# A change to a kernel

A Trainium2 kernel in Tile for eight cores. Each change is traced through the code before it is run; then its result is given, and at the end why.

## The inputs

From the reference program:

~~~python
D_MODEL = 1024
BATCH = 1
SEQ = 128
DEPTH = 1
DEC_BATCH = 1
DEC_SEQ = 512
PAST_LEN = 256
GRID_W = 64
POS_BASE = 10000.0
EPS = 1e-6
HG_HEADS = 4
HG_DK = 128
HG_DV = 128
HG_WIDTH = HG_HEADS * HG_DV
HG_CHUNK = 16
SG_GROUPS = 4
SG_WIDTH = 512
SG_GROUP_DIM = SG_WIDTH // SG_GROUPS
SG_CHUNK = 128
POOL_WINDOWS = (2, 4, 8, 16)
POOL_WIDTH = 512
POOL_GROUP_DIM = POOL_WIDTH // len(POOL_WINDOWS)
N_BRANCH = 3
IN_COLS = 5 * HG_WIDTH + 2 * SG_WIDTH + POOL_WIDTH + N_BRANCH * D_MODEL
D_FF = 2816
CONV_WIDTH = 3
N_MOD = 6
kernel_name = "hybrid_hgrn2_sgmlp_pool_diffusion_step"
_drawn_inputs = setup_float32
def setup_float32(seed: int = 0) -> dict:
    key = jax.random.key(0)
    ks = jax.random.split(key, 32)
    f32 = jnp.float32
    nrm = lambda k, shape, s: jax.random.normal(k, shape, f32) * s
    D = D_MODEL
    return {
        'x_prompt': nrm(ks[0], (BATCH, SEQ, D), 1.0),
        'x_sample': nrm(ks[1], (DEC_BATCH, DEC_SEQ, D), 1.0),
        'c': nrm(ks[2], (DEC_BATCH, D), 1.0),
        'state_hgrn': nrm(ks[3], (DEC_BATCH, DEPTH, 2, HG_HEADS, HG_DK, HG_DV), 0.5),
        'c_ctx': nrm(ks[4], (D,), 1.0),
        'norm_mix': 1.0 + nrm(ks[5], (DEPTH, D), 0.05),
        'norm_ffn': 1.0 + nrm(ks[6], (DEPTH, D), 0.05),
        'w_ada': nrm(ks[7], (DEPTH, D, N_MOD * D), 0.5 * D ** -0.5),
        'b_ada': nrm(ks[8], (DEPTH, N_MOD * D), 0.02),
        'w_in': nrm(ks[9], (DEPTH, D, IN_COLS), D ** -0.5),
        'lb_logits': nrm(ks[10], (DEPTH, 2, HG_WIDTH), 0.5),
        'hg_norm': 1.0 + nrm(ks[11], (DEPTH, HG_DV), 0.05),
        'w_branch_hg': nrm(ks[12], (DEPTH, HG_WIDTH, D), HG_WIDTH ** -0.5),
        'w_branch_sg': nrm(ks[13], (DEPTH, SG_WIDTH, D), SG_WIDTH ** -0.5),
        'w_branch_pool': nrm(ks[14], (DEPTH, POOL_WIDTH, D), POOL_WIDTH ** -0.5),
        'w_out': nrm(ks[15], (DEPTH, D, D), D ** -0.5),
        'sg_norm': 1.0 + nrm(ks[16], (DEPTH, SG_WIDTH), 0.05),
        'sg_w': nrm(ks[17], (DEPTH, SG_GROUPS, SG_CHUNK, SG_CHUNK), SG_CHUNK ** -0.5),
        'sg_b': 1.0 + nrm(ks[18], (DEPTH, SG_GROUPS, SG_CHUNK), 0.1),
        'pool_w': nrm(ks[19], (DEPTH, len(POOL_WINDOWS), POOL_GROUP_DIM, POOL_GROUP_DIM), POOL_GROUP_DIM ** -0.5),
        'pool_scale': 1.0 + nrm(ks[20], (DEPTH, POOL_WIDTH), 0.1),
        'ffn_up': nrm(ks[21], (DEPTH, D, 2 * D_FF), D ** -0.5),
        'ffn_conv_w': nrm(ks[22], (DEPTH, CONV_WIDTH, 2 * D_FF), CONV_WIDTH ** -0.5),
        'ffn_conv_b': nrm(ks[23], (DEPTH, 2 * D_FF), 0.02),
        'ffn_down': nrm(ks[24], (DEPTH, D_FF, D), D_FF ** -0.5),
        'final_norm': 1.0 + nrm(ks[25], (D,), 0.05),
    }
def setup_float32(seed=0):
    import zlib
    import numpy as np
    out = dict(_drawn_inputs(seed))
    spreads = {}
    factors = {'state_hgrn': 25.202,
     'norm_ffn': 4.078,
     'hg_norm': 8.0,
     'sg_norm': 8.0,
     'sg_b': 5.271,
     'pool_scale': 4.014,
     'ffn_conv_b': 8.0}
    for name, (base, spread) in spreads.items():
        noise = np.random.default_rng([zlib.crc32(name.encode()), seed]).standard_normal(out[name].shape)
        drawn = base * np.exp(spread * noise) if base else spread * noise
        out[name] = __import__('jax').numpy.asarray(drawn.astype(out[name].dtype))
    for name, factor in factors.items():
        out[name] = (out[name] * factor).astype(out[name].dtype)
    return out
def setup_inputs():
    return {k: jnp.asarray(v).astype(jnp.bfloat16) for k, v in setup_float32(0).items()}
~~~

## The kernel

This version passes the check below. Parts that the changes do not touch are left out, as marked.

~~~python
import numpy as np
import ml_dtypes
import concourse.bass as bass
from concourse import mybir
F32 = mybir.dt.float32
BF = mybir.dt.bfloat16
U16 = mybir.dt.uint16
I32 = mybir.dt.int32
AF = mybir.ActivationFunctionType
ALU = mybir.AluOpType
G8 = [list(range(8))]
D = 1024
EPS = 1e-6
NLEV = 7
def input_shard_spec():
    return {}
def _consts():
    bf = ml_dtypes.bfloat16
    t = np.arange(128)
    s_, t_ = np.meshgrid(t, t, indexing="ij")
    T = np.zeros((NLEV + 2, 128, 128), np.float32)
    M = np.zeros((6, 128, 32), np.uint16)
    for lv in range(NLEV):
        B = 128 >> lv
        m = (t_ // B) * B + B // 2 - 1
        right = (t_ % B) >= B // 2
        T[lv] = np.where(right, (s_ > m) & (s_ <= t_), (s_ > t_) & (s_ <= m))
    T[NLEV] = s_ <= t_
    T[NLEV + 1] = s_ > t_
    u, v = np.meshgrid(np.arange(32), np.arange(32), indexing="ij")
    for n, B in enumerate((32, 16, 8, 4, 2)):
        M[n] = np.tile((u // B == v // B) & (u % B < B // 2) & (v % B >= B // 2), (4, 1))
    M[5] = np.tile(u == v, (4, 1))
# ... lines 34 to 44 left out
        def full(n):
            a = np.zeros((n, n), np.float32)
            for q in range(n):
                lo, hi = max(q - w // 2, 0), min(q + w // 2, n)
                a[lo:hi, q] = 1.0 / (hi - lo)
                a[q, q] -= 1.0
            return a
# ... lines 52 to 60 left out
        per.append(np.concatenate(cols, axis=1))
    return np.stack(per).astype(np.uint16), pos
def kernel(tc, ins, outs):
# ... lines 64 to 68 left out
    sp = nc.sync.partition_id()
# ... lines 70 to 72 left out
    V, A, P, T = nc.vector, nc.scalar, nc.gpsimd, nc.tensor
    NT, NM = (NLEV + 2) * 128, 6 * 32
    SET6 = "natural_log_exp_and_others"
    def dep(a, b, sync=False):
        tc.add_manual_dep(a.ins, b.ins.name, mybir.DependencyInfo(
            mybir.DependencyClass.Sync if sync else mybir.DependencyClass.NoSync, mybir.DependencyReason.DATA),
            reason="order")
    last = {}
    def load(out, in_, after=None, eng=None):
        eng = eng or nc.sync
        i = eng.dma_start(out=out, in_=in_)
        if id(eng) in last:
            dep(i, last[id(eng)])
        last[id(eng)] = i
        if after is not None:
            dep(i, after, True)
        return i
    import contextlib
    st = contextlib.ExitStack()
    with st:
        cp = st.enter_context(tc.sbuf_pool(name="const", bufs=1))
        wp = st.enter_context(tc.sbuf_pool(name="wts", bufs=1))
        wk = st.enter_context(tc.sbuf_pool(name="work", bufs=1))
        swb = contextlib.ExitStack()
        wb = swb.enter_context(tc.sbuf_pool(name="wbr", bufs=1))
        sq_st = contextlib.ExitStack()
        p0 = sq_st.enter_context(tc.sbuf_pool(name="p0", bufs=1))
        xo = p0.tile([80, D], BF, name="xo")
        pos_t = p0.tile([80, D], BF, name="pos_t")
        rowsA = cp.tile([16, 128], BF, name="rowsA")
        idt = cp.tile([128, 128], BF, name="idt")
        load(xo[0:64, :], ins["x_sample"][0].rearrange("(j r i) d -> r j i d", j=4, r=8)[
            bass.ds(sp, 1), :, :, :].rearrange("a j i d -> (a j) i d"))
        load(xo[64:80, :], ins["x_prompt"][0][bass.ds(sp * 16, 16), :])
        load(pos_t[:], c_pos[bass.ds(sp, 1), :, :].rearrange("a p f -> p (a f)"))
        load(rowsA[0:8, :], ins["c_ctx"].rearrange("(a b) -> a b", b=128), eng=nc.scalar)
        load(rowsA[8:16, :], ins["c"][0].rearrange("(a b) -> a b", b=128), eng=nc.scalar)
        load(idt[:], c_id[:, :], eng=nc.scalar)
        pre6 = A.preload_act_table_set(SET6)
        dep(pre6, last[id(nc.scalar)])
        wada_v = ins["w_ada"][0].rearrange("(k p) c -> p k c", p=128)
        wadaA = wb.tile([128, 8, 256], BF, name="wadaA")
        load(wadaA[:], wada_v[:, :, bass.ds(sp * 256, 256)])
        badaA = cp.tile([1, 256], BF, name="badaA")
        load(badaA[:], ins["b_ada"][:, bass.ds(sp * 256, 256)])
        rows = cp.tile([64, 128], BF, name="rows")
        RO = {}
# ... lines 120 to 126 left out
        NR = r0
        win = ins["w_in"][0].rearrange("(k p) c -> p k c", p=128)
        wf = wb.tile([128, 8, 128], BF, name="wf")
        wq = wb.tile([128, 8, 128], BF, name="wq")
        wi = wb.tile([128, 8, 320], BF, name="wi")
        wg = wb.tile([128, 8, 512], BF, name="wg")
        hs = sp // 2
        ds_ = sp % 2
        load(wf[:], win[:, :, bass.ds(hs * 128 + ds_ * 512 + 512, 128)])
        CA = cp.tile([128, NT + NM + 128 + 768], U16, name="CA")
        Tt = CA[:, 0:NT].bitcast(BF).rearrange("p (l f) -> p l f", f=128)
        Mt = CA[:, NT:NT + NM].rearrange("p (l f) -> p l f", f=32)
        causal = CA[:, NT + NM:NT + NM + 128].bitcast(BF)
        bandt = CA[:, NT + NM + 128:].bitcast(BF).rearrange("p (l f) -> p l f", f=128)
        load(wq[:], win[:, :, bass.ds(hs * 128, 128)])
        load(wi[:, :, 0:128], win[:, :, bass.ds(hs * 128 + 1536, 128)])
        ones = cp.tile([128, 128], BF, name="ones")
        V.memset(ones[:], 1.0)
        eps = cp.tile([128, 1], F32, name="eps")
        V.memset(eps[:], EPS)
        def gather(src, dst, pat="R p f -> S p R f"):
            with tc.collective(replica_groups=G8, shared_outs=[dst], sems=1) as cc:
                inc = cc.remote_dma_broadcast_einops(dst, src, remote_sem=cc.sems[0], repeat=pat)
                cc.wait_inc(cc.sems[0], inc, acquire=[dst])
        def a2a(src, dst, pat="R p S f -> S p R f"):
            with tc.collective(replica_groups=G8, shared_outs=[dst], sems=1) as cc:
                inc = cc.remote_dma_broadcast_einops(dst, src, remote_sem=cc.sems[0], rearrange=pat)
                cc.wait_inc(cc.sems[0], inc, acquire=[dst])
        def bc(ap, n):
            return ap.unsqueeze(2).to_broadcast([ap.shape[0], ap.shape[1], n])
        vec = cp.tile([128, 64], F32, name="vec")
        hT_own = None
        xT = wk.tile([128, 8, 80], F32, name="xT")
        hT = wk.tile([128, 8, 640], BF, name="hT", tag="hT")
        cw = cp.tile([128, 6, 4], F32, name="cw")
        wsT = cp.tile([128, 128], BF, name="wsT")
        bcol = cp.tile([128, 1], F32, name="bcol")
        modA = wk.tile([128, 2, 8, 2], F32, name="modA")
        modB = wk.tile([128, 4, 8, 2], F32, name="modB")
        sc = wk.tile([128, 8, 2], BF, name="sc")
        A1 = wk.tile([128, 8, 2], F32, name="A1")
        xf = wk.tile([80, D], BF, name="xf")
        xgr = [p0.tile([128, 8, 328 - 8 * h], BF, name=f"xg{h}") for h in range(2)]
        xgs = [t[:, :, 0:320].rearrange("p r (k t) -> p r k t", k=4) for t in xgr]
        xhTs = [wk.tile([128, 328 - 8 * h], BF, name=f"xhT{h}") for h in range(2)]
        with tc.psum_pool(name="ps0", bufs=1) as ps0:
            pr = ps0.tile([128, 16], BF, name="pr")
            wt0 = ps0.tile([128, 512], F32, name="wt0")
            T.matmul(wt0[:, 0:64], lhsT=ones[:], rhs=ones[:, bass.ds(tpid % 2 * 64, 64)], start=True, stop=True)
            T.transpose(pr[:], rowsA[:], idt[:16, :16])
            vc = wk.tile([128, 16], F32, name="vc")
            ivc = V.tensor_copy(vc[:], pr[:])
            ec = wk.tile([128, 16], F32, name="ec")
            i0 = A.activation(ec[:], vc[:], AF.Exp, scale=-1.0)
            dep(i0, pre6)
            V.tensor_scalar(ec[:], ec[:], float(2.0 ** 60), None, op0=ALU.min)
            A.activation(ec[:], ec[:], AF.Ln, bias=1.0)
            iec = A.activation(ec[:], ec[:], AF.Exp, scale=-1.0)
            isc = V.tensor_tensor(sc[:], vc[:].rearrange("p (s k) -> p k s", s=2),
                            ec[:].rearrange("p (s k) -> p k s", s=2), op=ALU.mult)
            ixf = V.tensor_tensor(xf[:], xo[:], pos_t[:], op=ALU.add)
            dep(ixf, isc)
            sq = p0.tile([80, D], BF, name="sq")
            ss = wk.tile([80, 1], F32, name="ss")
            i0 = A.activation(sq[:], xf[:], AF.Square, accum_out=ss[:])
            dep(i0, iec)
            A.activation(ss[:], ss[:], AF.Ln, scale=1.0 / D, bias=eps[:80, :])
            A.activation(ss[:], ss[:], AF.Exp, scale=-0.5)
            xh = p0.tile([80, D], BF, name="xh")
            pm = ps0.tile([128, 2, 2], F32, name="pm")
            for m in range(2):
                for k in range(8):
                    T.matmul(pm[:, m, :], lhsT=wadaA[:, k, m * 128:m * 128 + 128], rhs=sc[:, k, :], start=k == 0, stop=False)
                T.matmul(pm[:, m, :], lhsT=badaA[:, m * 128:m * 128 + 128], rhs=ones[0:1, 0:2], start=False, stop=True)
            pmf = pm[:].rearrange("p m s -> p (m s)")
            V.tensor_copy(xhTs[0][:, 320:324], pmf)
            V.tensor_tensor(xhTs[0][:, 324:328], pmf, xhTs[0][:, 320:324], op=ALU.subtract)
            for h in range(2):
                V.tensor_scalar(xh[:, h * 512:h * 512 + 512], xf[:, h * 512:h * 512 + 512], ss[:], None, op0=ALU.mult)
                px = ps0.tile([128, 4, 80], BF, name=f"px{h}")
                for k in range(4):
                    ipx = T.transpose(px[:, k, :], xh[:, (h * 4 + k) * 128:(h * 4 + k + 1) * 128], idt[:80, :80])
                ixh = V.tensor_copy(xhTs[h][:, 0:320], px[:].rearrange("p k t -> p (k t)"))
                gather(xhTs[h][:], xgr[h][:])
            pv = ps0.tile([128, 64], BF, name="pv")
            i_ = T.transpose(pv[:, :NR], rows[:NR, :], idt[:NR, :NR])
            dep(i_, ipx)
            for _ in range(7):
                i_ = T.matmul(wt0[:], lhsT=idt[:], rhs=wadaA[:, 0:2, :].rearrange("p a c -> p (a c)"), start=True, stop=True)
                dep(i_, ipx)
            prev = i_
            ivec = V.tensor_copy(vec[:, :NR], pv[:, :NR])
            dep(ivec, ixh)
            V.tensor_tensor(modA[:].rearrange("p t (r f) s -> p (t r) (f s)", r=4), xgr[0][:, :, 320:324], xgr[0][:, :, 324:328], op=ALU.add)
            V.scalar_tensor_tensor(A1[:], modA[:, 1], 1.0, bc(vec[:, RO["nmix"]:RO["nmix"] + 8], 2), op0=ALU.add, op1=ALU.mult)
            mods_i = []
            for k in range(8):
                xg = xgs[k // 4]
                mod_i = V.tensor_scalar(hT[:, k, 0:512].rearrange("p (j r i) -> p r j i", j=4, r=8),
                                        xg[:, :, k % 4, 0:64].rearrange("p r (j i) -> p r j i", j=4),
                                        A1[:, k, 1:2], modA[:, 0, k, 1:2], op0=ALU.mult, op1=ALU.add)
                mods_i.append(mod_i)
                A.activation(hT[:, k, 512:640].rearrange("p (r i) -> p r i", r=8), xg[:, :, k % 4, 64:80],
                             AF.Identity, scale=A1[:, k, 0:1], bias=modA[:, 0, k, 0:1])
            load(CA[:, 0:NT + NM + 128], c_all[bass.ds(sp, 1), :, 0:NT + NM + 128].rearrange("a p f -> p (a f)"), after=mods_i[1])
            for k_, off in enumerate((2560, 3072, 3584)):
                load(wi[:, :, 128 + 64 * k_:192 + 64 * k_], win[:, :, bass.ds(sp * 64 + off, 64)])
            s0 = cp.tile([128, 128], BF, name="s0")
            load(s0[:], ins["state_hgrn"].rearrange("b l e h k v -> (b l e h) k v")[
                bass.ds(ds_ * 4 + hs, 1), :, :].rearrange("a k v -> k (a v)"))
            load(CA[:, NT + NM + 128:], c_all[bass.ds(sp, 1), :, NT + NM + 128:].rearrange("a p f -> p (a f)"))
            load(wg[:, :, 384:512], win[:, :, bass.ds(hs * 128 + 2048, 128)])
            for gi in (2, 0, 1):
                load(wg[:, :, gi * 128:gi * 128 + 128], win[:, :, bass.ds(sp * 128 + 4096 + gi * 1024, 128)])
            wadaB = wb.tile([128, 8, 512], BF, name="wadaB")
            sgw = cp.tile([128, 128], BF, name="sgw")
            load(sgw[:], ins["sg_w"][0][bass.ds(hs, 1), :, :].rearrange("a t s -> t (a s)"))
            rows2 = cp.tile([1, 128], BF, name="rows2")
            load(rows2[:], ins["sg_b"][0][bass.ds(hs, 1), :])
            vgain = cp.tile([128, 64], BF, name="vgain")
            load(vgain[:], ins["sg_norm"][0][bass.ds(sp * 64, 64)].partition_broadcast(128))
            crows = cp.tile([4, 704], BF, name="crows")
            cwv = ins["ffn_conv_w"][0].rearrange("w (a c) -> w a c", a=2)
            load(crows[0:3, :].rearrange("w (a c) -> w a c", a=2), cwv[:, :, bass.ds(sp * 352, 352)])
            load(crows[3:4, :].rearrange("w (a c) -> w a c", a=2),
                 ins["ffn_conv_b"].rearrange("w (a c) -> w a c", a=2)[:, :, bass.ds(sp * 352, 352)])
        sq_st.close()
        s2 = contextlib.ExitStack()
        p2 = s2.enter_context(tc.sbuf_pool(name="p2", bufs=1, reuse_waits="tile"))
        o_snd = wk.tile([128, 8, 80], BF, name="o_snd")
        o_rcv = wk.tile([128, 8, 80], BF, name="o_rcv")
        sg_snd = wk.tile([64, 8, 80], BF, name="sg_snd")
        sg_rcv = wk.tile([64, 8, 80], BF, name="sg_rcv")
        pz_snd = wk.tile([128, 8, 128], BF, name="pz_snd")
        pz_rcv = wk.tile([128, 8, 128], BF, name="pz_rcv")
        P.memset(pz_snd[64:128, :, 48:128], 0.0)
        g_snd = wk.tile([128, 3, 8, 80], BF, name="g_snd")
        thg = wk.tile([128, 3, 8, 80], BF, name="thg")
        hgate = wk.tile([128, 4, 80], F32, name="hgate")
        merged = wk.tile([128, 8, 80], BF, name="merged")
        A2 = wk.tile([128, 8, 2], F32, name="A2")
        wsg = wb.tile([64, 8, D], BF, name="wsg")
        wpl = wb.tile([64, 8, 128], BF, name="wpl")
        wbp = wb.tile([128, 4, D], BF, name="wbp")
        wbh = wb.tile([128, 4, D], BF, name="wbh")
        wo = wb.tile([128, 8, D], BF, name="wo")
        wu = wp.tile([128, 8, 2, 352], BF, name="wu")
        wd = wp.tile([128, 3, D], BF, name="wd")
        with tc.psum_pool(name="psX", bufs=1) as psX, tc.psum_pool(name="psB", bufs=2) as psB:
            zf = psX.tile([128, 5, 128], F32, name="zf", tag="x")
            zqs = psB.tile([128, 512], F32, name="zqs", tag="w")
            zqp = psB.tile([128, 128], F32, name="zqp", tag="w")
# ... lines 279 to 290 left out
            eq = p2.tile([128, 640], F32, name="eq")
# ... lines 292 to 294 left out
            e = p2.tile([128, 5, 128], F32, name="e")
# ... lines 296 to 299 left out
            L = p2.tile([128, 5, 128], F32, name="L")
            A.activation(L[:], e[:], AF.Ln, bias=1.0)
            Lb = p2.tile([128, 5, 128], BF, name="Lb")
            iLb = V.tensor_copy(Lb[:], L[:])
            f = p2.tile([128, 5, 128], F32, name="f")
            A.activation(f[:], L[:], AF.Exp, scale=-1.0)
            ktok = p2.tile([128, 5, 128], BF, name="ktok")
            V.tensor_tensor(ktok[:], e[:], f[:], op=ALU.mult)
            A.activation(eq[:], eq[:], AF.Exp, scale=-1.0)
            PM = p2.tile([128, 2, 640], BF, name="PM")
            q1 = vp % 2
            def slot(e_, lo, hi):
                return PM[:, bass.ds(e_, 1), lo:hi].rearrange("p a t -> p (a t)")
            for src, lo, hi in ((zqs, 0, 512), (zqp, 512, 640)):
                V.scalar_tensor_tensor(slot(1 - q1, lo, hi), src[:], float(128 ** -0.5), eq[:, lo:hi], op0=ALU.mult, op1=ALU.mult)
            pk = psB.tile([128, 5, 128], BF, name="pk", tag="w")
# ... lines 316 to 318 left out
            Eall = p2.tile([128, NLEV + 1, 640], BF, name="Eall")
            Ev = []
            for l0, l1 in ((0, 4), (4, 8)):
                Dp = psB.tile([128, 4, 128], F32, name="Dp", tag="d")
# ... lines 323 to 328 left out
            Wc = p2.tile([128, 5, 32], BF, name="Wc")
            V.memset(Wc[:], 0.0)
            def blocks(dst, g0, g1):
                for j in range(5):
                    for b in range(4):
                        c0 = j * 128 + b * 32
                        T.matmul(dst[b * 32:b * 32 + 32, j, :], lhsT=g0[:, c0:c0 + 32], rhs=g1[:, c0:c0 + 32], start=True, stop=True)
            X = psX.tile([128, 5, 128], F32, name="X", tag="x")
            for lv in range(NLEV):
                B = 128 >> lv
                Dp = psB.tile([128, 4, 128], F32, name="Dp", tag="d")
                for j in range(4):
                    T.matmul(Dp[:, j, :], lhsT=Lb[:, j, :], rhs=Tt[:, lv, :], start=True, stop=True)
                E = Eall[:, lv, :]
# ... lines 343 to 353 left out
                else:
                    W = psB.tile([128, 5, 32], F32, name="W", tag="w")
                    blocks(W, Gt, Gt)
                    V.copy_predicated(Wc[:], Mt[:, lv - 2, :].unsqueeze(1).to_broadcast([128, 5, 32]), W[:])
                if lv == 1:
                    Dp = psB.tile([128, 4, 128], F32, name="Dp", tag="d")
                    for j in range(4):
                        T.matmul(Dp[:, j, :], lhsT=Tt[:, NLEV + 1, :], rhs=Lb[:, j, :], start=True, stop=True)
                    kend = p2.tile([128, 5, 128], BF, name="kend")
                    A.activation(Eall[:, NLEV, 0:512], Dp[:].rearrange("p j t -> p (j t)"), AF.Exp, scale=-1.0)
                    V.tensor_tensor(kend[:].rearrange("p j t -> p (j t)"), Eall[:, NLEV, :], ktok[:].rearrange("p j t -> p (j t)"), op=ALU.mult)
                    pdc = psB.tile([128, 5, 2], F32, name="pdc", tag="w")
                    for j in range(5):
                        T.matmul(pdc[:, j, :], lhsT=Lb[:, j, :], rhs=ones[:, 0:2], start=True, stop=True)
                    dec = p2.tile([128, 10], F32, name="dec")
                    A.activation(dec[:], pdc[:].rearrange("p j s -> p (j s)"), AF.Exp, scale=-1.0)
                if lv == 4:
                    Dp = psB.tile([128, 4, 128], F32, name="Dp", tag="d")
                    for j in range(4):
                        T.matmul(Dp[:, j, :], lhsT=Lb[:, j, :], rhs=Tt[:, NLEV, :], start=True, stop=True)
                    qpre = p2.tile([128, 4, 128], BF, name="qpre")
                    A.activation(qpre[:], Dp[:], AF.Exp, scale=-1.0)
                    V.tensor_tensor(qpre[:].rearrange("p j t -> p (j t)"), qpre[:].rearrange("p j t -> p (j t)"), slot(1 - q1, 0, 512), op=ALU.mult)
                if lv == 2:
                    W = psB.tile([128, 5, 32], F32, name="W", tag="w")
                    blocks(W, PM[:, 0, :], PM[:, 1, :])
                    V.copy_predicated(Wc[:], Mt[:, 5, :].unsqueeze(1).to_broadcast([128, 5, 32]), W[:])
                    Ssb = p2.tile([128, 5, 128], BF, name="Ssb")
# ... lines 382 to 393 left out
            itok = p2.tile([128, 5, 128], BF, name="itok")
            ztok = p2.tile([128, 5, 192], BF, name="ztok")
            for j0, j1 in ((0, 4), (4, 5)):
                zi = psB.tile([128, 4, 128], F32, name="zi", tag="f")
# ... lines 398 to 401 left out
            for j0, j1 in ((0, 2), (2, 4), (4, 5)):
                zi = psB.tile([128, 2, 192], F32, name="zu", tag="f")
# ... lines 404 to 407 left out
            U = psB.tile([128, 4, 128], F32, name="U", tag="d")
            for j in range(4):
                T.matmul(U[:, j, :], lhsT=kend[:, j, :], rhs=itok[:, j, :], start=True, stop=True)
            Up = psB.tile([128, 128], F32, name="Up", tag="w")
            iU = T.matmul(Up[:], lhsT=kend[:, 4, :], rhs=itok[:, 4, :], start=True, stop=True)
            Sall = p2.tile([128, 4, 128], F32, name="Sall")
            tp = [q1 * 3, q1 + 1, 2 - q1, q1 * (-3) + 3]
            def dsl(t, e_):
                return t[:, bass.ds(e_, 1), :].rearrange("p a v -> p (a v)")
# ... lines 417 to 421 left out
            Sb = p2.tile([128, 4, 128], BF, name="Sb")
            V.tensor_copy(Sb[:], Sall[:])
            oT = psX.tile([128, 5, 128], F32, name="oT", tag="x")
# ... lines 425 to 429 left out
            sfin = wk.tile([128, 128], BF, name="sfin")
            V.tensor_copy(sfin[:], Up[:])
            uv = p2.tile([128, 5, 128], BF, name="uv")
# ... lines 433 to 435 left out
            vsq = p2.tile([128, 5, 64], F32, name="vsq")
            V.tensor_tensor(vsq[:], uv[:, :, 64:128], uv[:, :, 64:128], op=ALU.mult)
            vss = p2.tile([128, 5], F32, name="vss")
            ivss = V.tensor_reduce(vss[:], vsq[:], axis=mybir.AxisListType.X, op=ALU.add)
            vssa = p2.tile([128, 8, 5], F32, name="vssa")
            gather(vss[:], vssa[:])
            a2a(o_snd[:], o_rcv[:])
            pws = psB.tile([128, 128], BF, name="pws", tag="w")
            T.transpose(pws[:], sgw[:], idt[:])
            V.tensor_copy(wsT[:], pws[:])
            pb = psB.tile([128, 2], F32, name="pb", tag="w")
            T.matmul(pb[:], lhsT=rows2[:], rhs=ones[0:1, 0:2], start=True, stop=True)
            V.tensor_copy(bcol[:], pb[:, 0:1])
            ppl = psX.tile([64, 5, 128], F32, name="ppl", tag="x")
# ... lines 450 to 458 left out
            px2 = psB.tile([128, 8, 80], BF, name="px2", tag="w")
# ... lines 460 to 465 left out
            zg_ = psB.tile([128, 384], F32, name="zg_", tag="f")
# ... lines 467 to 470 left out
            tg = p2.tile([128, 384], F32, name="tg")
# ... lines 472 to 477 left out
            osum = wk.tile([128, 4, 80], F32, name="osum")
            ov = o_rcv[:].rearrange("p (h e) t -> p h e t", e=2)
            iosum = V.tensor_tensor(osum[:], ov[:, :, 0, :], ov[:, :, 1, :], op=ALU.add)
            osq = p2.tile([128, 4, 80], BF, name="osq")
            iosq = V.tensor_tensor(osq[:], osum[:], osum[:], op=ALU.mult)
            def spatial():
                vr = p2.tile([128, 5], F32, name="vr")
                sp_o["vr"] = V.tensor_reduce(vr[:], vssa[:].rearrange("p r j -> p j r"), axis=mybir.AxisListType.X, op=ALU.add)
                va = p2.tile([128, 5], F32, name="va")
                vb = p2.tile([128, 5], F32, name="vb")
# ... lines 488 to 495 left out
                vn = p2.tile([128, 5, 64], BF, name="vn")
# ... lines 497 to 499 left out
                pmx = psB.tile([128, 320], F32, name="pmx", tag="w")
                sp_o["pmx"] = T.matmul(pmx[:], lhsT=wsT[:], rhs=vn[:].rearrange("p j c -> p (j c)"), start=True, stop=True)
                osg = p2.tile([128, 5, 64], BF, name="osg")
                V.scalar_tensor_tensor(osg[:], pmx[:].rearrange("p (j c) -> p j c", j=5), bcol[:], uv[:, :, 0:64], op0=ALU.add, op1=ALU.mult)
                psg = psB.tile([64, 5, 128], BF, name="psg", tag="w")
# ... lines 505 to 509 left out
            ors = wk.tile([128, 320], F32, name="ors")
            hgh = wk.tile([128, 1], F32, name="hgh")
# ... lines 512 to 515 left out
            og = wk.tile([128, 4, 80], F32, name="og")
            for a, b, c_ in ((0, 32, zr[:, :, 0, 0:32]), (32, 64, zr[:, :, 1, 0:32]), (64, 80, zr[:, :, 0, 32:48])):
                iog.append(V.scalar_tensor_tensor(og[:, :, a:b], c_, hg_, osum[:, :, a:b], op0=ALU.mult, op1=ALU.mult))
            pp1 = psB.tile([128, 4, 80], F32, name="pp1", tag="w")
# ... lines 520 to 523 left out
            pss = psB.tile([128, 320], F32, name="pss", tag="w")
            ipss = T.matmul(pss[:], lhsT=ones[:], rhs=osq[:].rearrange("p h t -> p (h t)"), start=True, stop=True)
            dep(ipss, ipp)
            pool_o = wk.tile([128, 4, 80], BF, name="pool_o")
# ... lines 528 to 530 left out
            for n_, m in enumerate((2, 0, 1)):
                zs = psB.tile([128, 512], F32, name="zs", tag="d")
                zp = psB.tile([128, 128], F32, name="zp", tag="f")
# ... lines 534 to 555 left out
            on = wk.tile([128, 4, 80], BF, name="on")
            ion = V.tensor_tensor(on[:].rearrange("p h t -> p (h t)"), og[:].rearrange("p h t -> p (h t)"), ors[:], op=ALU.mult)
            badaB = cp.tile([1, 512], BF, name="badaB")
# ... lines 559 to 566 left out
        s3 = contextlib.ExitStack()
        p3 = s3.enter_context(tc.sbuf_pool(name="p3", bufs=1, reuse_waits="tile"))
        GW = ((0, 33), (32, 80))
        x1c = [wk.tile([128, 8, hi - lo], F32, name=f"x1{n}") for n, (lo, hi) in enumerate(GW)]
        h2c = [wk.tile([128, 8, hi - lo], BF, name=f"h2o{n}") for n, (lo, hi) in enumerate(GW)]
        h2g = [wk.tile([128, 8, 8, hi - lo], BF, name=f"h2g{n}") for n, (lo, hi) in enumerate(GW)]
        with tc.psum_pool(name="psC", bufs=2, reuse_waits="tile") as psC:
            macc = p3.tile([128, 2, 320], BF, name="macc")
            pe_b = [None]
            def branch(gi, kt, lhs, rhs):
                pb_ = psC.tile([128, 2, 512], F32, name="pb_", tag="big", bufs=3)
                for b in range(2):
                    for m in range(4):
                        for k in range(kt):
                            M_ = b * 4 + m
                            pe_b[0] = T.matmul(pb_[:, b, m * 80:(m + 1) * 80], lhsT=lhs(k, M_), rhs=rhs(k), start=k == 0, stop=k == kt - 1)
                th = thg[:, gi].rearrange("p (b m) t -> p b (m t)", b=2)
                return pb_[:, :, 0:320], th
            pmB = psC.tile([128, 4, 2], F32, name="pmB", tag="s")
# ... lines 586 to 589 left out
            modB_own = wk.tile([128, 8], F32, name="modB_own")
            imb = V.tensor_copy(modB_own[:], pmB[:].rearrange("p m s -> p (m s)"))
            gather(modB_own[:], modB[:].rearrange("p t (r f) s -> p (t r) (f s)", r=2))
            mt = p3.tile([128, 2, 320], BF, name="mt")
# ... lines 594 to 608 left out
            for q in range(2):
                for a in range(2):
                    load(wu[:, q * 4:q * 4 + 4, a, :], wuv[:, q * 4:q * 4 + 4, a, bass.ds(sp * 352, 352)], after=imrg)
            V.tensor_scalar(modB[:, 0], modB[:, 0], 0.5, None, op0=ALU.mult)
            V.scalar_tensor_tensor(A2[:], modB[:, 2], 1.0, bc(vec[:, RO["nffn"]:RO["nffn"] + 8], 2), op0=ALU.add, op1=ALU.mult)
            pc = psC.tile([128, 6, 4], BF, name="pc", tag="s")
            for a in range(2):
                for m in range(3):
                    w = 128 if m < 2 else 96
                    i_ = T.transpose(pc[:w, a * 3 + m, :], crows[:, a * 352 + m * 128:a * 352 + m * 128 + w], idt[:4, :4])
                    dep(i_, pe_b[0])
            for a in range(2):
                A.activation(cw[:, a * 3:a * 3 + 2, :], pc[:, a * 3:a * 3 + 2, :], AF.Copy)
                A.activation(cw[:96, a * 3 + 2, :], pc[:96, a * 3 + 2, :], AF.Copy)
            wt1 = psC.tile([128, 2, 512], F32, name="wt1", tag="big", bufs=3)
            for _ in range(3):
                i_ = T.matmul(wt1[:, 0, :], lhsT=idt[:], rhs=wbp[:, 0, 0:512], start=True, stop=True)
                dep(i_, pe_b[0])
                wlast = i_
            xadd, laststat = [], None
            po = [psC.tile([128, 4, 80], F32, name=f"po{b}", tag="s") for b in range(2)]
            for kh in range(2):
                for M_ in range(8):
                    for k in range(kh * 4, kh * 4 + 4):
                        i_ = T.matmul(po[M_ // 4][:, M_ % 4, :], lhsT=wo[:, k, M_ * 128:(M_ + 1) * 128],
                                      rhs=merged[:, k, :], start=k == 0 and M_ % 4 == 0, stop=k == 7 and M_ % 4 == 3)
                        dep(i_, wlast)
                        wlast = i_
            for n, (lo, hi) in enumerate(GW):
                x1, h2o, w = x1c[n], h2c[n], hi - lo
                parts = [(lo, min(hi, 64), 1)] + ([(64, hi, 0)] if hi > 64 else [])
                sq_ = p3.tile([128, 8, w], BF, name=f"sqa{n}")
                xn = p3.tile([128, 8, w], F32, name=f"xn{n}")
                for b in range(2):
                    B4 = slice(b * 4, b * 4 + 4)
                    for l_, h_, s in parts:
                        i_ = V.tensor_tensor(x1[:, B4, l_ - lo:h_ - lo], po[b][:, :, l_:h_],
                                             bc(modB[:, 0, B4, s], h_ - l_), op=ALU.mult)
                        if xadd:
                            dep(i_, xadd[-1])
                    xadd.append(V.tensor_tensor(x1[:, B4, :], x1[:, B4, :], xT[:, B4, lo:hi], op=ALU.add))
                    A.activation(sq_[:, B4, :], x1[:, B4, :], AF.Square)
                    for l_, h_, s in parts:
                        i_ = V.tensor_tensor(xn[:, B4, l_ - lo:h_ - lo], x1[:, B4, l_ - lo:h_ - lo], bc(A2[:, B4, s], h_ - l_), op=ALU.mult)
                    if n == 0:
                        xadd.append(i_)
                p_ = psC.tile([128, w], F32, name=f"pa{n}", tag="big", bufs=3)
                for k in range(8):
                    if n == 1 and k in (0, 4):
                        for _ in range(2 + k // 2):
                            i_ = T.matmul(wt1[:, 0, 0:256], lhsT=idt[:], rhs=wbp[:, 0, 0:256], start=True, stop=True)
                            dep(i_, laststat)
                            laststat = i_
                    i_ = T.matmul(p_[:], lhsT=ones[:], rhs=sq_[:, k, :], start=k == 0, stop=k == 7)
                    if laststat is not None:
                        dep(i_, laststat)
                    laststat = i_
                r_ = p3.tile([128, w], F32, name=f"ra{n}")
                i_ = A.activation(r_[:], p_[:], AF.Ln, scale=1.0 / D, bias=eps[:])
                dep(i_, pre6)
                lastexp = A.activation(r_[:], r_[:], AF.Exp, scale=-0.5)
                V.tensor_tensor(xn[:], xn[:], r_[:].unsqueeze(1).to_broadcast([128, 8, w]), op=ALU.mult)
                for l_, h_, s in parts:
                    V.tensor_tensor(h2o[:, :, l_ - lo:h_ - lo], xn[:, :, l_ - lo:h_ - lo], bc(modB[:, 1, :, s], h_ - l_), op=ALU.add)
                gather(h2o[:].rearrange("p k t -> p (k t)"), h2g[n][:].rearrange("p r k t -> p r (k t)"))
        sall = wk.tile([128, 8, 128], BF, name="sall")
        gather(sfin[:], sall[:])
        s3.close()
        swb.close()
        lt = st.enter_context(tc.sbuf_pool(name="late", bufs=1, reuse_waits="tile"))
        UW, UL = (257, 259, 129), (256, 258, 128)
        CW = (32, 32, 16)
        h2n = [lt.tile([128, 8, UW[n]], BF, name=f"h2n{n}") for n in range(3)]
        P.memset(h2n[1][:, :, 130:131], 0.0)
        first, nats = {}, {}
        def natural(n):
            ga = h2g[0][:].rearrange("p r k t -> p k r t")
# ... lines 686 to 701 left out
        xhi = [lt.tile([128, 8, w], BF, name=f"xhi{n}") for n, w in enumerate(CW)]
        xlo = [lt.tile([128, 8, w], BF, name=f"xlo{n}") for n, w in enumerate(CW)]
# ... lines 704 to 712 left out
        acts = [[lt.tile([128, UL[n]], BF, name=f"act{n}{m}") for m in range(3)] for n in range(3)]
        y_snd = [lt.tile([128, 8, 8, w], BF, name=f"ysnd{n}") for n, w in enumerate(CW)]
        y_rcv = [lt.tile([128, 8, 8, w], BF, name=f"yrcv{n}") for n, w in enumerate(CW)]
        fos = [lt.tile([w, D], BF, name=f"fo{n}") for n, w in enumerate(CW)]
        falls = [lt.tile([w, 8, D], BF, name=f"fall{n}") for n, w in enumerate(CW)]
        with tc.psum_pool(name="psD", bufs=2, reuse_waits="tile") as psD:
            pe_prev = [None]
            def pe(i):
                dep(i, pe_prev[0])
                pe_prev[0] = i
                return i
            cvs, us, cvi = {}, {}, {}
            def up(n, ma=((0, 0), (0, 1), (1, 0), (1, 1), (2, 0), (2, 1)), conv_=True):
                for m, a in ma:
                    w = 128 if m < 2 else 96
                    U = psD.tile([128, UW[n]], F32, name="U", tag=f"u{a}")
# ... lines 729 to 741 left out
            def conv(n, ma):
                L_ = UL[n]
                for m, a in ma:
                    w = 128 if m < 2 else 96
                    U = us[n, m, a]
                    ci = a * 3 + m
                    cv = lt.tile([128, L_], F32, name=f"cv{a}{n}", bufs=2)
                    cb = lt.tile([128, L_], BF if a else F32, name=f"cb{a}{n}", bufs=2)
# ... lines 750 to 763 left out
                    sl = lt.tile([128, L_], BF, name=f"sl{n}", bufs=2)
# ... lines 765 to 767 left out
            def down(n, mid=None):
                for M_ in range(8):
                    y = psD.tile([128, 256], F32, name="y", tag="y", bufs=4)
                    for k in range(3):
                        w = 128 if k < 2 else 96
                        lw = wd[:w, k, M_ * 128:(M_ + 1) * 128]
                        if n == 1:
                            a_ = acts[1][k][:w, :]
                            rhs = bass.AP(a_.tensor, a_.offset, [list(a_.ap[0]), [130, 2], [1, 128]])
                            pe(T.matmul(y[:].rearrange("p (b t) -> p b t", b=2), lhsT=lw, rhs=rhs, start=k == 0, stop=k == 2))
                        else:
                            pe(T.matmul(y[:], lhsT=lw, rhs=acts[n][k][:w, :], start=k == 0, stop=k == 2))
                    for jn, (j0, j1, s) in enumerate(((0, 2, 1),) if n == 0 else ((0, 1, 1), (1, 2, 0))):
                        g = modB[:, 3, M_, s:s + 1]
# ... lines 782 to 785 left out
                        else:
                            evac[n, 0, M_] = i_ = V.tensor_scalar(o_, i_, g, None, op0=ALU.mult)
                    if mid is not None and M_ == 2:
                        mid()
                a2a(y_snd[n][:].rearrange("p r m t -> p r (m t)"), y_rcv[n][:].rearrange("p r m t -> p r (m t)"))
            def down_last(k0, k1):
                for k in range(k0, k1):
                    w = 128 if k < 2 else 96
                    for M_ in range(8):
                        pe(T.matmul(yl[YB[M_]][:, M_ - YO[YB[M_]], :], lhsT=wd[:w, k, M_ * 128:(M_ + 1) * 128], rhs=acts[2][k][:w, :],
                                    start=k == 0 and M_ in YO, stop=k == 2 and M_ in (3, 4, 7)))
                if k1 == 3:
                    for M_ in range(5, 8):
                        ievl = A.activation(y_snd[2][:, :, M_, :], yl[2][:, M_ - 5, :].rearrange("p (r i) -> p r i", r=8), AF.Copy, scale=modB[:, 3, M_, 1:2])
                    evac[2] = V.tensor_tensor(y_snd[2][:, :, 0:4, :].rearrange("p r m i -> p m r i"),
                                              yl[0][:].rearrange("p m (r i) -> p m r i", r=8),
                                              modB[:, 3, 0:4, 1:2].unsqueeze(3).to_broadcast([128, 4, 8, 16]), op=ALU.mult)
                    V.tensor_scalar(y_snd[2][:, :, 4, :], yl[1][:, 0, :].rearrange("p (r i) -> p r i", r=8), modB[:, 3, 4, 1:2], None, op0=ALU.mult)
                    evac["l"] = ievl
                    a2a(y_snd[2][:].rearrange("p r m t -> p r (m t)"), y_rcv[2][:].rearrange("p r m t -> p r (m t)"))
            def total(n):
                y2 = psD.tile([128, 8, CW[n]], F32, name=f"y2{n}", tag="y", bufs=4)
                y2f = y2[:].rearrange("p m t -> p (m t)")
                pe(T.matmul(y2f, lhsT=idt[:], rhs=xhi[n][:].rearrange("p m t -> p (m t)"), start=True, stop=False))
                pe(T.matmul(y2f, lhsT=idt[:], rhs=xlo[n][:].rearrange("p m t -> p (m t)"), start=False, stop=False))
                for r in range(8):
                    pe(T.matmul(y2f, lhsT=idt[:], rhs=y_rcv[n][:, r].rearrange("p m t -> p (m t)"), start=False, stop=r == 7))
                return y2
            o1 = outs[1][0].rearrange("(j r i) d -> j i r d", j=4, r=8)
            fx, rs = {}, {}
            def start(n):
                w = CW[n]
                x2 = total(n)
                xb2 = lt.tile([128, 8, w], BF, name=f"xb2{n}")
                i_ = V.tensor_tensor(xb2[:], x2[:], bc(vec[:, RO["fin"]:RO["fin"] + 8], w), op=ALU.mult)
                first["x20" if n == 0 else f"xb{n}"] = i_
                sq_ = lt.tile([128, 8, w], BF, name=f"sqf{n}")
                first[f"sq{n}"] = A.activation(sq_[:], x2[:], AF.Square)
                fx[n] = (sq_, xb2)
            def final(n):
                w = CW[n]
                sq_, xb2 = fx[n]
                p_ = psD.tile([w, 1], F32, name=f"pq{n}", tag="y", bufs=4)
                for k in range(8):
                    pe(T.matmul(p_[:], lhsT=sq_[:, k, :], rhs=ones[:, 0:1], start=k == 0, stop=k == 7))
                r3 = lt.tile([w, 1], F32, name=f"r3{n}")
                if n == 0:
                    va = lt.tile([w, 1], F32, name="va3")
                    vb = lt.tile([w, 1], F32, name="vb3")
                    V.tensor_scalar(r3[:], p_[:], 1.0 / D, EPS, op0=ALU.mult, op1=ALU.add)
                    V.tensor_scalar(va[:].bitcast(I32), r3[:].bitcast(I32), 1, None, op0=ALU.arith_shift_right)
                    P.tensor_scalar(va[:].bitcast(I32), va[:].bitcast(I32), -1, 0x5F3759DF, op0=ALU.mult, op1=ALU.add)
                    for _ in range(2):
                        P.tensor_tensor(vb[:], va[:], va[:], op=ALU.mult)
                        P.tensor_tensor(vb[:], vb[:], r3[:], op=ALU.mult)
                        P.tensor_scalar(vb[:], vb[:], -0.5, 1.5, op0=ALU.mult, op1=ALU.add)
                        P.tensor_tensor(va[:], va[:], vb[:], op=ALU.mult)
                    r3 = va
                else:
                    i_ = A.activation(r3[:], p_[:], AF.Ln, scale=1.0 / D, bias=eps[:w])
                    dep(i_, pre6)
                    A.activation(r3[:], r3[:], AF.Exp, scale=-0.5)
                rs[n] = r3
            def scale(n):
                w = CW[n]
                xb2, r3 = fx[n][1], rs[n]
                pfs = [psD.tile([w, 512], BF, name=f"pf{n}{h}", tag=f"u{h}" if n else "y", bufs=2 if n else 4)[:] for h in range(2)]
                for k in range(8):
                    pe(T.transpose(pfs[k // 4][:, (k % 4) * 128:(k % 4) * 128 + 128], xb2[:, k, :], idt[:]))
                first["fo", n] = A.activation(fos[n][:, 0:512], pfs[0], AF.Copy, scale=r3[:])
                V.tensor_scalar(fos[n][:, 512:1024], pfs[1], r3[:], None, op0=ALU.mult)
            def send(n):
                gather(fos[n][:], falls[n][:])
                if n == 0:
                    pass
                elif n == 1:
                    nc.sync.dma_start(out=o1[2], in_=falls[1][0:16, :, :])
                    nc.scalar.dma_start(out=outs[0][0].rearrange("(r i) d -> i r d", r=8), in_=falls[1][16:32, :, :])
                else:
                    nc.sync.dma_start(out=o1[3], in_=falls[2][:, :, :])
# ... lines 866 to 868 left out
            wtile = psD.tile([128, 512], F32, name="wtile", tag="y", bufs=4)
            for _ in range(2):
                warm = T.matmul(wtile[:], lhsT=idt[:], rhs=wu[:, 0].rearrange("p a c -> p (a c)")[:, 0:512], start=True, stop=True)
                dep(warm, laststat)
                pe_prev[0] = warm
# ... lines 874 to 876 left out
            up(0)
            load(wd[:, 0:2, :], ins["ffn_down"][0][bass.ds(sp * 352, 256), :].rearrange("(k p) d -> p k d", p=128), after=convs[0])
            load(wd[0:96, 2, :], ins["ffn_down"][0][bass.ds(sp * 352 + 256, 96), :])
            for e_ in range(2):
                load(outs[2][0, 0, e_].rearrange("h k v -> k h v"), sall[:].rearrange("k (h e) v -> k e h v", e=2)[:, e_])
            up(1, ((0, 0), (0, 1), (1, 0)), False)
            conv(1, ((0, 0),))
            down(0)
            conv(1, ((0, 1), (1, 0)))
            dep(cvi[1, 0, 1], evac[0, 1, 5])
            dep(first[1, 0, 1], evac[0, 0, 6])
            up(1, ((1, 1), (2, 0), (2, 1)))
            start(0)
            up(2, ((0, 0), (0, 1)), False)
            down(1, lambda: final(0))
            scale(0)
            dep(first["fo", 0], evac[1, 1, 7])
            send(0)
            conv(2, ((0, 0), (0, 1)))
            dep(cvi[2, 0, 0], evac[1, 1, 4])
            dep(first[2, 0, 0], evac[1, 0, 4])
            up(2, ((1, 0), (1, 1), (2, 0), (2, 1)))
            start(1)
            pre6 = A.preload_act_table_set(SET6)
            for i_ in silus:
                dep(pre6, i_)
            dep(pre6, first["sq1"])
            yl = [psD.tile([128, 4, 128], F32, name=f"yl{b}", tag=f"u{b % 2}") for b in range(3)]
            YO, YB = (0, 4, 5), (0, 0, 0, 0, 1, 2, 2, 2)
            down_last(0, 3)
            for j in range(2):
                i_ = nc.sync.dma_start(out=o1[j], in_=falls[0][j * 16:j * 16 + 16, :, :])
                dep(i_, evac["l"], True)
            wt2 = psD.tile([128, 256], F32, name="wt2", tag="y", bufs=4)
            final(1)
            scale(1)
            send(1)
            for _ in range(2):
                pe(T.matmul(wt2[:], lhsT=idt[:], rhs=wu[:, 0].rearrange("p a c -> p (a c)")[:, 0:256], start=True, stop=True))
            start(2)
            final(2)
            scale(2)
            send(2)
            for q in ((0, 0, 1), (0, 1, 0), (0, 1, 1), (0, 2, 0)):
                dep(first[q], nats[1])
            dep(evac[1, 0, 2], first["x20"])
~~~

## The check

Each version is built for the chip and then run in the instruction-level simulator with its race detector on. The run must end, and the outputs must be finite and agree with the reference within bounds. A version can fail by a data race, a semaphore race, a deadlock, NaN or inf, wrong values, a read of memory that it has not written, or a refusal by the build. The simulator fills memory that was never written with NaN and refuses most reads of bytes that still belong to an earlier tile. Tile gives a tile its slot at its first write; tiles of one tag take their slots in the order in which the code first writes them, while other ready work may be reordered; a deadlock over slots is found when the kernel is built.

## Change 1, to the kernel above

~~~diff
--- before.py
+++ after.py
@@ -112,7 +112,8 @@
         dep(pre6, last[id(nc.scalar)])
         wada_v = ins["w_ada"][0].rearrange("(k p) c -> p k c", p=128)
         wadaA = wb.tile([128, 8, 256], BF, name="wadaA")
-        load(wadaA[:], wada_v[:, :, bass.ds(sp * 256, 256)])
+        for h in range(2):
+            load(wadaA[:, h * 4:h * 4 + 4, :], wada_v[:, h * 4:h * 4 + 4, bass.ds(sp * 256, 256)])
         badaA = cp.tile([1, 256], BF, name="badaA")
         load(badaA[:], ins["b_ada"][:, bass.ds(sp * 256, 256)])
         rows = cp.tile([64, 128], BF, name="rows")
@@ -139,7 +140,6 @@
         causal = CA[:, NT + NM:NT + NM + 128].bitcast(BF)
         bandt = CA[:, NT + NM + 128:].bitcast(BF).rearrange("p (l f) -> p l f", f=128)
         load(wq[:], win[:, :, bass.ds(hs * 128, 128)])
-        load(wi[:, :, 0:128], win[:, :, bass.ds(hs * 128 + 1536, 128)])
         ones = cp.tile([128, 128], BF, name="ones")
         V.memset(ones[:], 1.0)
         eps = cp.tile([128, 1], F32, name="eps")
@@ -184,30 +184,43 @@
             iec = A.activation(ec[:], ec[:], AF.Exp, scale=-1.0)
             isc = V.tensor_tensor(sc[:], vc[:].rearrange("p (s k) -> p k s", s=2),
                             ec[:].rearrange("p (s k) -> p k s", s=2), op=ALU.mult)
-            ixf = V.tensor_tensor(xf[:], xo[:], pos_t[:], op=ALU.add)
-            dep(ixf, isc)
             sq = p0.tile([80, D], BF, name="sq")
-            ss = wk.tile([80, 1], F32, name="ss")
-            i0 = A.activation(sq[:], xf[:], AF.Square, accum_out=ss[:])
-            dep(i0, iec)
-            A.activation(ss[:], ss[:], AF.Ln, scale=1.0 / D, bias=eps[:80, :])
-            A.activation(ss[:], ss[:], AF.Exp, scale=-0.5)
+            ss = wk.tile([80, 2], F32, name="ss")
+            for h in range(2):
+                ixf = V.tensor_tensor(xf[:, h * 512:h * 512 + 512], xo[:, h * 512:h * 512 + 512], pos_t[:, h * 512:h * 512 + 512], op=ALU.add)
+                if h:
+                    dep(isc, ixf)
+            i0 = A.activation(sq[:, 0:512], xf[:, 0:512], AF.Square, accum_out=ss[:, 0:1])
+            V.scalar_tensor_tensor(sq[:, 512:1024], xf[:, 512:1024], 1.0 / D, xf[:, 512:1024], op0=ALU.mult, op1=ALU.mult, accum_out=ss[:, 1:2])
+            V.tensor_scalar(ss[:, 1:2], ss[:, 1:2], EPS, None, op0=ALU.add)
+            A.activation(ss[:, 0:1], ss[:, 0:1], AF.Ln, scale=1.0 / D, bias=ss[:, 1:2])
+            A.activation(ss[:, 0:1], ss[:, 0:1], AF.Exp, scale=-0.5)
             xh = p0.tile([80, D], BF, name="xh")
             pm = ps0.tile([128, 2, 2], F32, name="pm")
+            ipm0 = []
+            for kh in range(2):
+                for m in range(2):
+                    for k in range(kh * 4, kh * 4 + 4):
+                        i_ = T.matmul(pm[:, m, :], lhsT=wadaA[:, k, m * 128:m * 128 + 128], rhs=sc[:, k, :], start=k == 0 and m == 0, stop=False)
+                        if kh:
+                            ipm0.append(i_)
             for m in range(2):
-                for k in range(8):
-                    T.matmul(pm[:, m, :], lhsT=wadaA[:, k, m * 128:m * 128 + 128], rhs=sc[:, k, :], start=k == 0, stop=False)
-                T.matmul(pm[:, m, :], lhsT=badaA[:, m * 128:m * 128 + 128], rhs=ones[0:1, 0:2], start=False, stop=True)
+                T.matmul(pm[:, m, :], lhsT=badaA[:, m * 128:m * 128 + 128], rhs=ones[0:1, 0:2], start=False, stop=m == 1)
             pmf = pm[:].rearrange("p m s -> p (m s)")
-            V.tensor_copy(xhTs[0][:, 320:324], pmf)
-            V.tensor_tensor(xhTs[0][:, 324:328], pmf, xhTs[0][:, 320:324], op=ALU.subtract)
             for h in range(2):
-                V.tensor_scalar(xh[:, h * 512:h * 512 + 512], xf[:, h * 512:h * 512 + 512], ss[:], None, op0=ALU.mult)
+                V.tensor_scalar(xh[:, h * 512:h * 512 + 512], xf[:, h * 512:h * 512 + 512], ss[:, 0:1], None, op0=ALU.mult)
                 px = ps0.tile([128, 4, 80], BF, name=f"px{h}")
                 for k in range(4):
                     ipx = T.transpose(px[:, k, :], xh[:, (h * 4 + k) * 128:(h * 4 + k + 1) * 128], idt[:80, :80])
                 ixh = V.tensor_copy(xhTs[h][:, 0:320], px[:].rearrange("p k t -> p (k t)"))
+                if h == 0:
+                    for i_ in ipm0:
+                        dep(i_, ipx)
+                    i_ = V.tensor_copy(xhTs[0][:, 320:324], pmf)
+                    V.tensor_tensor(xhTs[0][:, 324:328], pmf, xhTs[0][:, 320:324], op=ALU.subtract)
+                    dep(i_, ixh)
                 gather(xhTs[h][:], xgr[h][:])
+            load(wi[:, :, 0:128], win[:, :, bass.ds(hs * 128 + 1536, 128)], after=ixh)
             pv = ps0.tile([128, 64], BF, name="pv")
             i_ = T.transpose(pv[:, :NR], rows[:NR, :], idt[:NR, :NR])
             dep(i_, ipx)
@@ -650,8 +663,6 @@
                     A.activation(sq_[:, B4, :], x1[:, B4, :], AF.Square)
                     for l_, h_, s in parts:
                         i_ = V.tensor_tensor(xn[:, B4, l_ - lo:h_ - lo], x1[:, B4, l_ - lo:h_ - lo], bc(A2[:, B4, s], h_ - l_), op=ALU.mult)
-                    if n == 0:
-                        xadd.append(i_)
                 p_ = psC.tile([128, w], F32, name=f"pa{n}", tag="big", bufs=3)
                 for k in range(8):
                     if n == 1 and k in (0, 4):
@@ -821,6 +832,8 @@
                 first["x20" if n == 0 else f"xb{n}"] = i_
                 sq_ = lt.tile([128, 8, w], BF, name=f"sqf{n}")
                 first[f"sq{n}"] = A.activation(sq_[:], x2[:], AF.Square)
+                if n:
+                    dep(i_, first[f"sq{n}"])
                 fx[n] = (sq_, xb2)
             def final(n):
                 w = CW[n]
@@ -907,12 +920,12 @@
             for j in range(2):
                 i_ = nc.sync.dma_start(out=o1[j], in_=falls[0][j * 16:j * 16 + 16, :, :])
                 dep(i_, evac["l"], True)
-            wt2 = psD.tile([128, 256], F32, name="wt2", tag="y", bufs=4)
+            wt2 = psD.tile([128, 512], F32, name="wt2", tag="y", bufs=4)
             final(1)
             scale(1)
             send(1)
-            for _ in range(2):
-                pe(T.matmul(wt2[:], lhsT=idt[:], rhs=wu[:, 0].rearrange("p a c -> p (a c)")[:, 0:256], start=True, stop=True))
+            for _ in range(4):
+                pe(T.matmul(wt2[:], lhsT=idt[:], rhs=wu[:, 0].rearrange("p a c -> p (a c)")[:, 0:512], start=True, stop=True))
             start(2)
             final(2)
             scale(2)
~~~

### Trace

1. The hunks, in order.
   - The `wadaA` load becomes two, for k 0:4 and 4:8.
   - The load of `wi[:, :, 0:128]` moves behind the second `ixh`, with `after=ixh`.
   - `xf` is added in halves, and the order with `isc` is turned round. `ss` grows to [80, 2], its second column filled by VectorE.
   - The `pm` matmuls run in two k halves with one `start`. The second half is tied to `ipx`, and the copies of `pmf` move into the h == 0 trip.
   - One `xadd.append(i_)` goes.
   - In `start(n)`, for n > 0, `xb2` is tied behind the Square.
   - `wt2` grows to 512 columns, with four warm matmuls in place of two.

2. `wadaA` load. Trip h=0 writes k 0..3 and trip h=1 writes k 4..7, so all 8 x 256 columns are covered. Both sides take 4 k rows of 256 columns. Matmuls with k < 4 read the first piece and the rest read the second. Tile waits on each piece. Every byte has its writer.

3. `wi` load. `load` chains it behind the previous sync load, and `after=ixh` adds a Sync edge on a VectorE copy. Could the sync queue then wait on something behind this load? `ixh` needs `xh`, `idt`, `xf` and `ss`. These come from `xo`, `pos_t` and `idt`, all loaded earlier. The next sync load printed afterwards is `CA`, after `mods_i[1]`, which needs the first gather and `vec`. `vec` comes from `rows`, whose loads are in left-out lines before this place. `wi[:, :, 0:128]` is wanted only by the projections in the later `psX`/`psB` block. No cycle and no early reader.

4. `xf` and `isc`. `for h in range(2)` covers columns 0:512 and 512:1024. `dep(isc, ixf)` makes an instruction traced earlier wait for one traced later. Does the second `ixf` depend on `isc`? It reads `xo` and `pos_t` and writes `xf`; `isc` reads `vc` and `ec` and writes `sc`. They share no bytes, so the edge closes no loop.

5. Row statistic. ScalarE gives `ss[:,0]` the sum of squares over 512 columns. VectorE computes (xf · 1/D) · xf over the other 512, with its sum in `ss[:,1]`, then adds EPS. The Ln takes `ss0/D + ss1`, which is the sum over 1024 divided by D, plus EPS. The exponential with scale -0.5 gives the same reciprocal root as before.
   - `accum_out` is float32. Both tensor inputs are the same SBUF tile, so their start quadrants agree. The scalar is an immediate.
   - The two engines write different halves of `sq` and different columns of `ss`. The Ln reads both columns after their writers, under waits that Tile makes.
   - `xh` now scales by `ss[:, 0:1]`, the finished column.

6. The Square lost `dep(i0, iec)`. May it run among the other activations? It touches none of `ec`. The Trainium skill's ScalarE page states that a back-end pass puts a table load before each activation that needs one, so a different order costs time and not values.

7. `pm` group. The order is m=0 k 0..3, m=1 k 0..3, m=0 k 4..7, m=1 k 4..7, then the two bias matmuls. Only m=0 k=0 has `start`. Does m=1 k=0 then add to stale data? `pm` is [128, 2, 2] float32, 16 bytes per partition in one bank, and the output covers all four quadrants. The Trainium skill's PSUM page says the first matmul's clear covers the whole bank on the quadrants written, and later groups in disjoint columns overwrite where the bit is clear. So m=1 k=0 overwrites, and its next trips add.
   - Could m=1 k=0 be issued before m=0 k=0? Both need `sc` and the same load of `wadaA`, and both write the one bank of `pm`, where Tile gives two TensorE instructions queue order as traced, so the earlier traced one goes first.

8. `dep(i_, ipx)` on the eight k >= 4 matmuls. `ipx` here is the fourth transpose of h=0. It needs `xh`, hence `ss` and `xf`, and nothing from `pm`. The bias matmuls follow in the same columns. `px0`, `px1`, `pm`, `pr`, `wt0` and `pv` are six separate one-buffer tiles, so no slot is awaited.

9. `pmf` copies. In trip h=0, the copy to columns 320:324 waits for `ixh`, then the subtract reads one PSUM input and one SBUF input, which VectorE may do. Both stand before `gather(xhTs[0][:], ...)`, so columns 320:328 are written before the send. `dep(i_, ixh)` follows the subtract in the text, but `i_` is still the copy and the subtract reads its output. Closed.

10. `xadd`. The removed append only made the n=1 multiply wait for the last n=0 `xn`. `x1c`, `sq_` and `xn` are separate per n. The data waits on `po` and `A2` remain.

11. `start(1)` and `start(2)`. `i_` (VectorE) and the Square (ScalarE) both read `x2`, one bank: 8 x 32 x 4 = 1024 bytes, and 512 for n=2. The new edge places `i_` behind the Square, which was traced later. Does the Square already wait for `i_`? It neither reads nor overwrites `xb2`, and neither instruction writes `x2`, so there is no read-after-write, write-after-read or write-after-write pair. An edge would come only from serializing the two engines on one bank in traced order. With such an edge the two would wait on each other; without one the new line only places `i_` behind the Square in the schedule. The code does not print which holds. The tracked dependency kinds need a write, which favours no edge.
    - `dep(pre6, first["sq1"])` points from a later preload to that Square, and the Square needs only `total(1)`. No loop there.

12. `wt2`. 512 float32 is 2048 bytes, exactly one bank, and tag `y` already holds a 512-column tile in `wtile`. `wu[:, 0]` flattens to 704 columns, so 0:512 is inside. It has four writes and no reader, and its first write still stands after `final(1)`.

13. Weighing. The start-up arithmetic, the bank clear and the retimed loads all close. The riskiest new access is the pair of reads of `x2` in `start`, closed by `dep(i_, first[f"sq{n}"])` provided no reverse edge exists for two reads. A deadlock there is the main alternative. The expected outcome is that the version passes.

Verdict before the run: it passes the check (chance of passing: 66 in 100).

### Result

The version deadlocked.

~~~text
concourse.bass_interp.DeadlockException: Deadlock detected!
Core 0, ins I-1855, InstTensorTensor from kernel.py::831 deadlocked waiting for instruction I-1857, InstActivation from kernel.py::834 to start in instruction I-1855
Core 0, ins I-1857, InstActivation from kernel.py::834 deadlocked waiting for instruction I-1855, InstTensorTensor from kernel.py::831 to complete in instruction I-1857
Core 0, ins I-1858, InstLoadActFuncSet from kernel.py::913 deadlocked waiting for instruction I-1857, InstActivation from kernel.py::834 to start in instruction I-1858
Core 0, ins I-1899, InstMatmult from kernel.py::843 deadlocked waiting for instruction I-1857, InstActivation from kernel.py::834 to complete in instruction I-1899
Core 0, ins I-1900, InstMatmult from kernel.py::843 deadlocked waiting for instruction I-1857, InstActivation from kernel.py::834 to complete in instruction I-1900
Core 0, ins I-1900, InstMatmult from kernel.py::843 deadlocked waiting for instruction I-1899, InstMatmult from kernel.py::843 to start in instruction I-1900
Core 0, ins I-1901, InstMatmult from kernel.py::843 deadlocked waiting for instruction I-1900, InstMatmult from kernel.py::843 to start in instruction I-1901
Core 0, ins I-1902, InstMatmult from kernel.py::843 deadlocked waiting for 
~~~

## Trying a fix

Step 11 found this loop as its alternative. In start(1), I-1855 (`xb2`, line 831) waits for I-1857 (Square, line 834) to start, by the new `dep`; I-1857 waits for I-1855 to complete, the two reads of one PSUM bank being serialized as traced. `start(2)` repeats it.

~~~diff
--- before.py
+++ after.py
@@ -829,10 +829,11 @@
                 x2 = total(n)
                 xb2 = lt.tile([128, 8, w], BF, name=f"xb2{n}")
+                sq_ = lt.tile([128, 8, w], BF, name=f"sqf{n}")
+                if n:
+                    first[f"sq{n}"] = A.activation(sq_[:], x2[:], AF.Square)
                 i_ = V.tensor_tensor(xb2[:], x2[:], bc(vec[:, RO["fin"]:RO["fin"] + 8], w), op=ALU.mult)
                 first["x20" if n == 0 else f"xb{n}"] = i_
-                sq_ = lt.tile([128, 8, w], BF, name=f"sqf{n}")
-                first[f"sq{n}"] = A.activation(sq_[:], x2[:], AF.Square)
-                if n:
-                    dep(i_, first[f"sq{n}"])
+                if n == 0:
+                    first[f"sq{n}"] = A.activation(sq_[:], x2[:], AF.Square)
                 fx[n] = (sq_, xb2)
             def final(n):
~~~

For n = 1 and n = 2 the Square is traced first, so the bank order itself places the `xb2` multiply behind it, as the change wanted, and no edge points back. The Square then needs only `total(n)`; the preload and the `pq1` matmuls follow it. For n = 0 the order stays. No tile or byte is added. What remains is a fault in the tail that the deadlock hid, such as around `wt2`; its slot order looks unchanged, so a pass is likely. Chance of passing: 88 in 100.

The patched version passed the check.

The check passed the patched version; it was not run on a chip. The loop in `start(1)` is gone, and so is the one that the same line made in `start(2)`, which the printed part of the message does not reach. The patch cures the fault for the check: the Square still comes first for n > 0, as the change wanted, and n = 0 keeps its order. It gives up only the `dep`, which the bank edge replaces. Deleting that line alone would open the loop too, but lose that order. No run tested the other hunks alone.

## Why change 1 failed

Tile serializes two engines' accesses to one PSUM bank within a tensor in traced order, and two reads count as such a pair. A manual dependency adds an edge and removes none, so one that points against the traced order of such a pair closes a loop. Before the change `start(n)` had the same two reads of `x2` and no `dep`, so only the bank edge stood between them.

On a chip. The build stops while the instructions are being ordered, so no program exists and nothing reaches a chip.

The trace in hindsight. Step 11 went wrong. It found the exact pair, asked the right question and named the edge that would close the loop. It then wrote that "The code does not print which holds", and that the tracked kinds need a write, which "favours no edge". PSUM differs from SBUF here: the Trainium skill's PSUM page counts a ScalarE read together with a VectorE read on one bank and quadrant as a collision, and Tile keeps such a pair apart. `x2` is one tile of 1024 or 512 bytes per partition, so both reads hit one bank and the edge was certain.

Step 13 repeated the error by calling the added `dep` the line that closes the risk. Step 11's remark that the edge on `pre6` makes no loop holds: that preload waits behind the cycle and is no part of it. The reason given there, that "the Square needs only `total(1)`", is false for the failing version, where the Square also waits for `i_`. It is true of the patched version.

Step 10 is too narrow, though harmlessly so. The removed `xadd.append(i_)` stood inside the loop over `b`, so it also made the n=0 multiply of b=1 wait for the `xn` of b=0.

To carry over. When a manual dependency makes one instruction wait for another traced after it, check whether the later one already waits for the earlier, directly or through others. Two engines on one PSUM bank of one tile carry such an edge in traced order even when both only read, and the reverse edge closes a cycle.
